# A change to a kernel

A Trainium2 kernel in Tile. Each change is traced through the code before it is run; then its result is given, and at the end why.

## The inputs

From the reference program:

~~~python
D_MODEL = 1024
BATCH = 1
SEQ = 2048
DEPTH = 1
DEC_BATCH = 1
DEC_SEQ = 512
PAST_LEN = 128
GRID_W = 64
D_MIX = D_MODEL
N_MIXERS = 4
GROUP_W = D_MIX // N_MIXERS
HEAD_DIM = 64
GROUP_HEADS = GROUP_W // HEAD_DIM
EPS = 1e-6
SGU_CHUNK = 128
DN_HEADS = GROUP_HEADS
DN_DK = HEAD_DIM
DN_DV = HEAD_DIM
DN_CHUNK = 64
CONV_K = 5
DN_CONV_CH = DN_HEADS * (2 * DN_DK + DN_DV)
ATT_HEADS = GROUP_HEADS
ATT_KV_HEADS = 2
ATT_QBLOCK = 128
ROPE_THETA = 10000.0
ROPE_AXIS_DIM = HEAD_DIM // 2
ROPE_FREQS = ROPE_AXIS_DIM // 2
POOL_WINDOWS = (2, 4, 8, 16)
POOL_GROUP = GROUP_W // len(POOL_WINDOWS)
IN_WIDTHS = (
    GROUP_W, GROUP_W, GROUP_W,
    DN_HEADS * DN_DK, DN_HEADS * DN_DK, DN_HEADS * DN_DV,
    DN_HEADS * DN_DV, 2 * DN_HEADS, 2 * DN_HEADS,
    ATT_HEADS * HEAD_DIM, ATT_KV_HEADS * HEAD_DIM,
    ATT_KV_HEADS * HEAD_DIM, ATT_HEADS * HEAD_DIM,
    GROUP_W, GROUP_W,
)
IN_COLS = sum(IN_WIDTHS)
kernel_name = "hybrid_parallel_group_encoder"
~~~

The reference program's inputs, by name, type and shape:

~~~text
x_prompt: float32 [1, 2048, 1024]
x_sample: float32 [1, 512, 1024]
norm_w: float32 [1, 1024]
w_in: float32 [1, 1024, 3088]
sgu_w: float32 [1, 4, 128, 128]
sgu_b: float32 [1, 4, 128]
conv_w: float32 [1, 5, 768]
a_log: float32 [1, 2, 4]
dt_bias: float32 [1, 2, 4]
dn_norm_w: float32 [1, 64]
q_norm_w: float32 [1, 64]
k_norm_w: float32 [1, 64]
pool_w: float32 [1, 4, 64, 64]
pool_scale: float32 [1, 256]
w_out: float32 [1, 1024, 1024]
~~~

## The kernel

This version passes the check below. Parts that the changes do not touch are left out, as marked.

~~~python
from contextlib import ExitStack
import concourse.bass as bass
import concourse.tile as tile
from concourse import mybir
from concourse._compat import with_exitstack
F32 = mybir.dt.float32
F16 = mybir.dt.float16
I32 = mybir.dt.int32
AF = mybir.ActivationFunctionType
ALU = mybir.AluOpType
AX = mybir.AxisListType
PSUM = bass.MemoryType.PSUM
DRAM = bass.MemoryType.DRAM
WS = 256.0
IWS = 1.0 / WS
MS = 1.0 / 16.0
EPS = 1e-6
KSC = 16.0
SSC = 8.0
DSC = 16.0
KNOW = False
EARLY = 4
RP = 500000
NAA = 3
MAGIC = float(0x5F3759DF)
class Trunk:
    BANKS = dict(A=("a0", "a1"), B=("b0", "b1"), C=("c",), D=("d0", "d1"), E=("e",),
                 S=("a0", "a1", "b1"), O=("b0",), M=("c", "d1", "d0"), X=("e",), P=("a0", "a1", "e"),
                 AA=("a0", "a1", "d0"), NA=("a0", "a1"), B0=("b0", "b1", "c", "e"), S0=("a0", "a1"), M0=("c", "b1"), X0=("e",),
                 M2=("c", "d1"), X1=("e", "d0"), X2=("e", "d0", "a0", "a1", "b1", "c"), S2=("a0", "a1", "b1"))
    def __init__(self, tc, NP, NS, ins, outs):
        self.tc, self.nc = tc, tc.nc
        self.I, self.O = ins, outs
        self.turn, self.pools = {}, []
        self.NP, self.NS = NP, NS
        self.T = NP + NS
        self.NB, self.NT = self.T // 512, self.T // 128
        self.seqs = [(0, NP), (NP, NS)]
        self.first = {s // 512 for s, n in self.seqs}
        self.last = {(s + n) // 512 - 1 for s, n in self.seqs}
    def rsqrt_pool(self, pool, y, x, shape, tag):
        G, V = self.nc.gpsimd, self.nc.vector
        t = pool.tile(shape, F32, tag=tag + "_t", name=tag + "_t", bufs=2)
        V.tensor_scalar(y.bitcast(I32), x.bitcast(I32), -0.5, MAGIC, op0=ALU.mult, op1=ALU.add)
        for _ in range(3):
            G.tensor_tensor(t, y, y, op=ALU.mult)
            G.tensor_tensor(t, t, x, op=ALU.mult)
            G.tensor_scalar(t, t, -0.5, 1.5, op0=ALU.mult, op1=ALU.add)
            G.tensor_tensor(y, t, y, op=ALU.mult)
    def rsqrt(self, pool, y, x, shape, tag):
        V = self.nc.vector
        t = pool.tile(shape, F32, tag=tag + "_t", name=tag + "_t", bufs=2)
        V.tensor_scalar(y.bitcast(I32), x.bitcast(I32), -0.5, MAGIC, op0=ALU.mult, op1=ALU.add)
        for _ in range(3):
            V.tensor_tensor(t, y, y, op=ALU.mult)
            V.scalar_tensor_tensor(t, t, -0.5, x, op0=ALU.mult, op1=ALU.mult)
            V.scalar_tensor_tensor(y, t, 1.5, y, op0=ALU.add, op1=ALU.mult)
    def pool(self, ctx, name, bufs=1, side="left"):
        p = ctx.enter_context(self.tc.tile_pool(name=name, bufs=bufs, side=side, reuse_waits="tile"))
        self.pools.append((name, p))
        return p
    def split3(self, parts, x, V=None):
        V = V or self.nc.vector
        for i, p in enumerate(parts):
            V.tensor_copy(p, x)
            if i < 2:
                V.tensor_tensor(x, x, p, op=ALU.subtract)
    def bank(self, tag, shape, name):
        g = self.BANKS[tag]
        self.turn[tag] = self.turn.get(tag, -1) + 1
        return self.ps.tile(shape, F32, tag=g[self.turn[tag] % len(g)], name=name, bufs=1)
    def split_w(self, pool, src, cols, tag, stage=None):
        nc = self.nc
        t = pool.tile([128, 2, 8, cols], F16, tag=tag, name=tag)
        for c in range(0, cols, 128):
            n = min(128, cols - c)
            w = self.stage() if stage is None else stage
            nc.sync.dma_start(w[:, :, :n], src[:, c:c + n].rearrange("(k p) c -> p k c", p=128))
            self.split_w_sb(t[:, :, :, c:c + n], w[:, :, :n])
        return t
    def stage(self):
        return self.st.tile([128, 8, 128], F32, tag="wst", name="wst")
    def split_w_sb(self, t, w):
        nc = self.nc
        nc.scalar.activation(t[:, 0], w, AF.Copy, scale=WS)
        nc.vector.scalar_tensor_tensor(t[:, 1], w, WS, t[:, 0], op0=ALU.mult, op1=ALU.subtract)
    def mm_fm(self, ps, w, x):
        pe = self.nc.tensor
        n = 0
        for k in range(8):
            for a, b in ((0, 0), (1, 0), (0, 1)):
                xk = x[k][:, b, :] if isinstance(x, list) else x[:, b, k, :]
                pe.matmul(ps, w[:, a, k, :], xk, start=n == 0, stop=n == 23)
                n += 1
    def mm_fm2(self, ps, w, x, mid=None):
        for k in range(8):
            for p, v in zip(ps, w):
                for i, (a, b) in enumerate(((0, 0), (1, 0), (0, 1))):
                    self.nc.tensor.matmul(p, v[:, a, k, :], x[k][:, b, :], start=k + i == 0, stop=k == 7 and i == 2)
            if mid and k == 3:
                mid()
    def consts(self, ctx):
        tc, nc, I = self.tc, self.nc, self.I
        self.cp = cp = self.pool(ctx, "const")
        self.nw = cp.tile([128, 8], F32, name="nw")
        self.ident = cp.tile([128, 128], F32, name="ident")
        self.ps = ctx.enter_context(tc.tile_pool(name="psum", bufs=1, space=PSUM))
        self.dram = ctx.enter_context(tc.tile_pool(name="dram", bufs=1, space=DRAM))
        NB, NT = self.NB, self.NT
        d = self.dram
        self.XS = [d.tile([128, 2, 8, 512], F16, name=f"xs{b}") for b in range(NB)]
        self.KX = [d.tile([4, 3, 64, 4, 2, 128], F16, name=f"kx{b}") for b in range(NB)]
        self.KV = [d.tile([4, 128, 512], F32, name=f"kv{b}") for b in range(NB)]
        self.MIX = [[d.tile([128, 2, 512], F16, name=f"mix{b}_{f}") for f in range(8)] for b in range(NB)]
        self.DG = [d.tile([128, 1024], F32, name=f"dg{b}") for b in range(NB)]
        self.XL = [d.tile([128, 1024], F32, name=f"xl{b}") for b in range(NB)]
        self.OD = [d.tile([128, 4, 256], F32, name=f"od{b}") for b in range(NB)]
        self.AT = [[d.tile([128, 2, 512], F16, name=f"at{t}_{i}") for i in range(2)] for t in range(NT)]
        self.SZ = [[d.tile([128, 512], F32, name=f"sz{b}_{f}") for f in range(4)] for b in range(NB)]
        self.QS = [d.tile([2, 4, 64, 512], F16, name=f"qs{b}") for b in range(NB)]
        self.KS = [d.tile([2, 2, 64, 512], F16, name=f"ks{b}") for b in range(NB)]
        self.TT = [[d.tile([128, 2, 512], F16, name=f"tt{t}_{i}") for i in range(2)] for t in range(NT)]
        self.DIF = [[d.tile([128, 512], F32, name=f"dif{b}_{f}") for f in range(2)] for b in range(NB)]
        self.MXD = [[d.tile([128, 512], F32, name=f"mxd{b}_{f}") for f in range(2)] for b in range(NB)]
        self.VT = [d.tile([128, 4, 260], F16, name=f"vt{b}") for b in range(NB)]
        self.LCJ = cp.tile([128, NT, 8], F32, name="lcj")
        self.C16 = cp.tile([128, NT, 3, 8], F16, name="c16")
        self.EG = [cp.tile([128, NT, 4], F32, name=f"eg{i}") for i in range(2)]
        self.NEG = [cp.tile([128, NT, 4], F32, name=f"neg{i}") for i in range(2)]
        self.KDS = [cp.tile([128, NT, 4], F32, name=f"kds{i}") for i in range(2)]
        self.EGT = cp.tile([128, NT, 8], F32, name="egt")
        self.RQK = cp.tile([128, NT, 8], F32, name="rqk")
    def load(self, name, shape, src=None, pool=None):
        t = (pool or self.cp).tile(shape, F32, tag=name, name=name)
        self.nc.sync.dma_start(t, self.I[name] if src is None else src)
        return t
    def late_consts(self, p):
        nc, I, cp = self.nc, self.I, self.cp
        load = lambda name, shape: self.load(name, shape, None, p)
        self.convw = load("convw", [128, 6, 5])
        self.ones2 = load("ones2", [128, 2])
# ... lines 142 to 144 left out
        for i, n in enumerate(("negf", "negb")):
            t = cp.tile([128, 128], F16, tag=n + "h", name=n)
            nc.gpsimd.dma_start(t, I[n])
            self.neg.append(t)
        self.id16 = cp.tile([128, 128], F16, name="id16")
        nc.vector.tensor_copy(self.id16, self.ident)
        self.dnw = cp.tile([128, 1], F32, name="dnw")
# ... lines 152 to 154 left out
        self.sel = cp.tile([24, 8], F16, name="sel")
        nc.gpsimd.dma_start(self.sel, I["sel"])
    def phase1(self):
        tc, nc, I = self.tc, self.nc, self.I
        V, A, G, PE = nc.vector, nc.scalar, nc.gpsimd, nc.tensor
        NB = self.NB
        with ExitStack() as ctx:
            P = lambda n, b: self.pool(ctx, n, b, "right")
            xp, ho, sp, rp = P("x1", 5), P("h1o", 1), P("s1", 2), P("raw", 2)
            wp, he, ep, gp = P("w1", 1), P("h1e", 1), P("e1", 2), P("gt", 1)
            W, C = {}, {}
            def get_w(c, stage=None):
                if c not in W:
                    if c == "tm":
                        W[c] = self.split_w(wp, I["wtm"], 400, "wtm")
                    else:
                        W[c] = self.split_w(wp, I["wg1"][:, c * 128:(c + 1) * 128], 128, f"w1_{c}", stage)
                return W[c]
            def sgu_consts():
                C["w"] = sgu = gp.tile([128, 4, 128], F32, name="sgu")
                nc.sync.dma_start(sgu, I["sguT"])
                C["b"] = sgb = gp.tile([128, 2, 128], F32, name="sgb")
                for h in range(4):
                    nc.sync.dma_start(sgb[(h % 2) * 64:(h % 2) * 64 + 64, h // 2, :],
                                      I["sgu_b"][h:h + 1, :].to_broadcast([64, 128]))
            raws, sums = {}, {}
            def row_sums(b):
                ss = sums[b] = sp.tile([128, 4], F32, tag="ssx", name="ssx")
                for tt in range(4):
                    t0 = b * 512 + tt * 128
                    xm = sp.tile([128, 1024], F32, tag="xm", name="xm")
                    nc.sync.dma_start(xm, I["x"][t0:t0 + 128, :])
                    A.activation(xm, xm, AF.Square, accum_out=ss[:, tt:tt + 1])
            def load_x(b):
                xt = []
                def load_xt(k):
                    if b == 0 and k > 4:
                        xk = ep.tile([128, 512], F32, tag="cv", name="xt") if k < 7 else \
                            ep.tile([128, 512], F32, tag="sq", name="xt", bufs=1)
                    else:
                        xk = xp.tile([128, 512], F32, tag="xt", name="xt")
                    nc.sync.dma_start(xk, I["xT"][k * 128:(k + 1) * 128, b * 512:(b + 1) * 512])
                    xt.append(xk)
                if b == 0:
                    r0 = rp.tile([128, 6, 516], F32, tag="raw", name="sq0")
                    x0 = rp.tile([128, 6, 516], F32, tag="raw", name="sq1")
                    sp_ = self.bank("D", [128, 4], "ss0")
                    for k in range(8):
# ... lines 203 to 210 left out
                        for tt in range(4):
                            PE.matmul(sp_[:, tt:tt + 1], sq[:, tt * 128:(tt + 1) * 128], self.ones[:, 0:1],
                                      start=k == 1 and tt == 0, stop=k == 7, skip_group_check=True)
                    nc.sync.dma_start(self.nw, I["norm_w"].rearrange("(k p) -> p k", p=128))
                    nc.sync.dma_start(self.ident, I["ident"])
                    get_w(0)
                    row_sums(1)
                    ss = sp.tile([128, 4], F32, tag="ss0", name="ss0")
                    V.tensor_scalar(ss, sp_, 1.0 / 1024.0, EPS, op0=ALU.mult, op1=ALU.add)
                else:
                    if b > 1:
                        row_sums(b)
                    for k in range(8):
                        load_xt(k)
                    ss = sums.pop(b)
                    V.tensor_scalar(ss, ss, 1.0 / 1024.0, EPS, op0=ALU.mult, op1=ALU.add)
                r = sp.tile([128, 4], F32, tag="rx", name="rx")
# ... lines 228 to 232 left out
                xs = (ho if b % 2 else he).tile([128, 2, 8, 512], F16, tag="xs", name="xs")
                for k in range(8):
# ... lines 235 to 237 left out
                    if k == 3:
                        C["stt"], C["act"] = stt.ins, act.ins
                    (V if b == 0 and k % 2 else G).tensor_tensor(xs[:, 1, k, :], xt[k], xs[:, 0, k, :], op=ALU.subtract)
                nc.sync.dma_start(self.XS[b], xs)
                return xs
            def conv(b):
# ... lines 244 to 246 left out
                for ct in range(6):
                    cv = ep.tile([128, 512], F32, tag="cv", name="cv")
# ... lines 249 to 252 left out
                    if ct < 4:
                        s, pair = 1 - ct // 2, ct % 2
                        dst = cv if s else ep.tile([128, 512], F32, tag=f"k{pair}", name="k", bufs=1)
                        A.activation(dst, cv, AF.Silu)
                        if not s:
                            keys.append(dst)
                        hl = ep.tile([128, 2, 512], F16, tag="hl", name="hl")
                        A.activation(hl[:, 0], dst, AF.Copy, scale=KSC)
                        V.scalar_tensor_tensor(hl[:, 1], dst, KSC, hl[:, 0], op0=ALU.mult, op1=ALU.subtract)
                        for par in range(2):
                            rows = slice(par * 64, par * 64 + 64)
                            for p in range(3):
                                nc.sync.dma_start(self.KX[b][:, p, :, par * 2 + pair, s, :].rearrange("t d f -> d t f"),
                                                  hl[rows, p % 2].rearrange("d (t f) -> d t f", t=4))
                        if not s:
                            continue
                        sq = ep.tile([128, 512], F32, tag="sq", name="sq", bufs=1)
# ... lines 270 to 273 left out
                    else:
                        v = ep.tile([128, 512], F32, tag=f"v{ct}", name="v", bufs=1)
                        C["silu"] = A.activation(v, cv, AF.Silu).ins
                        vs.append(v)
                x8 = ep.tile([128, 4, 8], F32, tag="x8", name="x8")
                V.tensor_scalar(x8[:, :, 4:8], sq_ps, EPS, None, op0=ALU.add)
                kv = ep.tile([128, 4, 2, 4, 64], F32, tag="kv", name="kv", bufs=1)
                heads = lambda x: x.rearrange("p (a b) d -> p a b d", a=2)
                turned = lambda x: x.rearrange("p b a d -> p a b d")
                def turn(t2, parts):
                    tp = self.bank("B", [128, 2, 2, 2, 64], "tp")
                    for i in range(2):
                        for pr in range(2):
                            tt = 2 * t2 + i
                            PE.transpose(tp[:, i, pr].rearrange("p a d -> p (a d)"),
                                         parts[pr][:, tt * 128:(tt + 1) * 128], self.ident)
                    return tp
                for t2 in range(2):
                    tp = turn(t2, keys)
                    sq = ep.tile([128, 2, 4, 64], F32, tag="sq", name="sqk", bufs=1)
# ... lines 294 to 302 left out
                vsc = ep.tile([128, 4, 4], F32, tag="vsc", name="vsc")
# ... lines 304 to 312 left out
            def qkv(b, xs):
                raw = rp.tile([128, 6, 516], F32, tag="raw", name="raw")
# ... lines 315 to 328 left out
            def tmajor(b, xs):
                w = get_w("tm")
                av = ep.tile([128, 4, 256], F32, tag="av", name="av", bufs=1)
                vt = ep.tile([128, 4, 2, 130], F16, tag="vt", name="vt", bufs=1)
# ... lines 333 to 350 left out
                sq = sp.tile([128, 16, 64], F32, tag="xm", name="sqa")
                A.activation(sq.rearrange("p a d -> p (a d)"), av.rearrange("p a d -> p (a d)"), AF.Square)
                s4 = sp.tile([128, 16], F32, tag="s4", name="s4")
                V.tensor_reduce(s4, sq, axis=AX.X, op=ALU.add)
                V.tensor_scalar(s4, s4, 1.0 / 64.0, EPS, op0=ALU.mult, op1=ALU.add)
                r4 = ep.tile([128, 16], F32, tag="r4", name="r4")
# ... lines 357 to 360 left out
            def sgu_mix(b, av):
                for ft in range(2):
                    mx = self.bank("D", [128, 4, 128], "mx")
                    for tt in range(4):
                        for hh in range(2):
                            h = 2 * ft + hh
                            PE.matmul(mx[hh * 64:(hh + 1) * 64, tt, :], av[:, tt, h * 64:(h + 1) * 64],
                                      C["w"][:, h, :], start=True, stop=True)
                    t1 = ep.tile([128, 4, 128], F32, tag="sq", name="t1", bufs=1)
                    V.tensor_tensor(t1, mx, C["b"][:, ft:ft + 1, :].to_broadcast([128, 4, 128]), op=ALU.add)
                    nc.sync.dma_start(self.MXD[b][ft], t1.rearrange("p t i -> p (t i)"))
            self.BA = gp.tile([128, self.NT, 16], F32, name="ba")
            self.ones = gp.tile([128, 128], F32, name="ones")
# ... lines 374 to 376 left out
            early = ho.tile([128, 2, 8, 512], F16, tag="xs", name="early").bitcast(F32).rearrange(
# ... lines 378 to 398 left out
    def gates(self, p):
        tc, nc, I = self.tc, self.nc, self.I
        V, A, G, PE = nc.vector, nc.scalar, nc.gpsimd, nc.tensor
# ... lines 402 to 404 left out
        T = lambda name, shape: p.tile(shape, F32, tag=name, name=name)
# ... lines 406 to 413 left out
        V.tensor_scalar(b, b, 1.0, None, op0=ALU.add)
# ... lines 415 to 417 left out
        V.tensor_tensor(xa, al, bc(dt), op=ALU.add)
        V.scalar_tensor_tensor(e, xa, -1.0, xa, op0=ALU.mult, op1=ALU.min)
        A.activation(e, e, AF.Exp)
        V.tensor_scalar(u, e, 1.0, None, op0=ALU.add)
        A.activation(l, u, AF.Ln)
        V.scalar_tensor_tensor(u, u, -1.0, e, op0=ALU.add, op1=ALU.subtract)
        V.tensor_tensor(l, l, u, op=ALU.subtract)
        V.scalar_tensor_tensor(l, xa, 0.0, l, op0=ALU.max, op1=ALU.add)
# ... lines 426 to 429 left out
        V.tensor_tensor(rk2, rk, rk, op=ALU.mult)
# ... lines 431 to 455 left out
    SRC = ("bz0", "bz1", "QA", "QB", "C", "D", "cz0", "cz1", "dz0", "dz1", "au0", "au1", "az0", "az1")
    def fold(self):
        nc, I, G, PE, A = self.nc, self.I, self.nc.gpsimd, self.nc.tensor, self.nc.scalar
        self.late = []
        self.W2, self.folded, self.nw2 = {}, {}, 0
        bd = self.wp.tile([128, 2, 128], F32, name="bd")
        G.memset(bd, 0.0)
        for g in range(4):
            r = slice((g % 2) * 64, (g % 2) * 64 + 64)
            nc.sync.dma_start(bd[r, g // 2, r], I["pool_w"][g])
        self.bd = bd
    def weights(self, *names):
        nc, I, PE, A = self.nc, self.I, self.nc.tensor, self.nc.scalar
# ... lines 469 to 475 left out
        for n in names:
            self.W2[n] = self.wp.tile([128, 2, 8, 128], F16, tag=f"w2_{self.nw2 % 5}", name="w2")
# ... lines 478 to 494 left out
    def phase2(self, names, ep, shared, after=None):
        tc, nc, I = self.tc, self.nc, self.I
        V, A, G, PE = nc.vector, nc.scalar, nc.gpsimd, nc.tensor
        NB, W = self.NB, self.W2
        second = "QA" not in names
        tags = "A" if shared else "X"
        if not second:
            wp = self.wp
            qw = wp.tile([128, 4], F32, name="qw")
# ... lines 504 to 506 left out
            pedge = wp.tile([128, 2, 2, 8], F32, name="pedge")
            nc.sync.dma_start(pedge, I["pedge"])
            pinv = wp.tile([128, 2], F32, name="pinv")
            nc.sync.dma_start(pinv, I["pinv"])
            rexp, blk = [], wp.tile([128, 8], F32, name="blk")
            nc.sync.dma_start(blk, I["blk"])
            for h in (4, 2):
                rexp.append(wp.tile([3 * h, 128], F16, name=f"rexp{h}"))
                nc.gpsimd.dma_start(rexp[-1], I[f"rexp{h}"])
            self.psc = wp.tile([128, 2], F32, name="psc")
            nc.sync.dma_start(self.psc, I["pool_scale"].rearrange("(f p) -> p f", p=128))
        def tmp(name, bufs=4):
            return ep.tile([128, 528], F32, tag="tmp", name=name, bufs=bufs)
        def tmp512(name):
            return tmp(name, 4)[:, 0:512]
        pools = {}
        def gate(n, xs, dst, tags):
            acc = self.bank(tags, [128, 512], "accz")
            self.mm_fm(acc, W[n], xs)
            A.activation(dst, acc, AF.Tanh, scale=0.5 * IWS)
            V.scalar_tensor_tensor(dst, dst, 1.0, acc, op0=ALU.add, op1=ALU.mult)
        def norm_sums(sq, h):
            sb = self.bank("NA", [128, 512], "ssp")
            for tt in range(4):
                PE.matmul(sb[:, tt * h:tt * h + h], sq[:, tt * 128:tt * 128 + 128], blk[:, 0:4] if h == 4 else blk[:, 4:6],
                          start=True, stop=True)
            s = ep.tile([128, 4, h], F32, tag=f"s{h}", name="s")
            V.tensor_scalar(s.rearrange("p t h -> p (t h)"), sb[:, 0:4 * h], 1.0 / 64.0, EPS, op0=ALU.mult, op1=ALU.add)
            r = ep.tile([128, 4, h], F32, tag=f"r{h}", name="r")
            self.rsqrt_pool(ep, r, s, [128, 4, h], f"r{h}")
            r16 = ep.tile([128, 4, 3, h], F16, tag=f"r16{h}", name="r16")
            self.split3([r16[:, :, i, :] for i in range(3)], r, G)
            return r16
        def norm_turn(r16, h):
            sb = self.bank("NA", [128, 512], "turned")
            for tt in range(4):
                PE.matmul(sb[0:3 * h, tt * 128:tt * 128 + 128], r16[:, tt].rearrange("p i h -> p (i h)"), self.id16,
                          start=True, stop=True)
            rt = ep.tile([12, 512], F16, tag="rt16", name="rt16", bufs=1)
            A.activation(rt[0:3 * h], sb[0:3 * h, :], AF.Copy)
            return rt
        def norm_spread(rt, h):
            rb = self.bank("NA", [128, 512], "rb")
            PE.matmul(rb, rexp[0 if h == 4 else 1], rt[0:3 * h], start=True, stop=True)
            return rb
# ... lines 552 to 557 left out
                def add(o, i, r, a, c, w):
                    n = 512 + 2 * w
                    j = 8 - w
                    G.tensor_tensor(o[r, j:j + n], i[r, j - a:j - a + n], i[r, j + c:j + c + n], op=ALU.add)
# ... lines 562 to 580 left out
        def store_qk(dst, s):
            if s.shape[2] == 2:
                for half in range(2):
                    for hl in range(2):
                        nc.sync.dma_start(dst[hl, :, half * 32:half * 32 + 32, :], s[:, hl, half, :])
            else:
                for half in range(2):
                    for hl in range(2):
                        nc.sync.dma_start(dst[hl, :, half * 32:half * 32 + 32, :], s[half * 64:half * 64 + 64, hl, 0, :])
        def rope_q(b, a, c, cs):
# ... lines 591 to 597 left out
            s = ep.tile([128, 2, 2, 512], F16, tag="qk16", name="q16", bufs=1)
# ... lines 599 to 602 left out
        def finish_k(b, kt, ks, rt, cs):
            with tc.high_priority(offset=4000000):
                rb = norm_spread(rt, 2)
                V.scalar_tensor_tensor(kt, kt, qw[:, 2:3], rb, op0=ALU.mult, op1=ALU.mult)
                V.scalar_tensor_tensor(ks, ks, qw[:, 3:4], rb, op0=ALU.mult, op1=ALU.mult)
            G.tensor_tensor(kt, kt, cs[:, 0], op=ALU.mult)
            G.tensor_tensor(ks, ks, cs[:, 1], op=ALU.mult)
            G.tensor_tensor(kt, kt, ks, op=ALU.add)
            s = ep.tile([128, 2, 2, 512], F16, tag="qk16", name="k16", bufs=1)[:, :, 0:1]
            A.activation(s[:, 0, 0], kt, AF.Copy)
            G.tensor_tensor(s[:, 1, 0], kt, s[:, 0, 0], op=ALU.subtract)
            store_qk(self.KS[b], s)
        late = self.late
        for b in range(NB):
# ... lines 617 to 619 left out
            for k in range(8):
                x = self.xp.tile([128, 2, 512], F16, tag="xs2", name="xs2", bufs=8)
# ... lines 622 to 650 left out
            def col(n):
                acc = self.bank("AA" if b < NAA else "A", [128, 512], "accq")
                self.mm_fm(acc, W[n], xs)
                return acc
            raw = [ep.tile([128, 528], F32, tag=f"raw{f}", name="rawp") for f in range(2)]
            q = [ep.tile([128, 512], F32, tag=f"q{i}", name="q", bufs=1) for i in range(2)]
            kt, ks = [ep.tile([128, 512], F32, tag=f"k{i}", name="k", bufs=1) for i in range(2)]
# ... lines 658 to 673 left out
            def turn():
                with urgent():
                    mid["r"] = norm_turn(rq, 4)
# ... lines 677 to 692 left out
            cs = ep.tile([128, 2, 512], F32, tag="cs", name="cs", bufs=1)
            nc.sync.dma_start(cs, I["rope"][:, :, t0:t0 + 512])
            rope_q(b, q[0], q[1], cs)
            def k_sums(st={}, a=(b, kt, ks), sqk=sqk, cs=cs):
                with urgent():
                    st["r"] = norm_sums(sqk, 2)
                def turn():
                    with urgent():
                        st["r"] = norm_turn(st["r"], 2)
                late.extend([turn, lambda: finish_k(*a, st["r"], cs)])
# ... lines 703 to 719 left out
    def phase3(self, kp, ap, post):
        tc, nc, I = self.tc, self.nc, self.I
        V, A, G, PE, NB = nc.vector, nc.scalar, nc.gpsimd, nc.tensor, self.NB
        with ExitStack() as ctx:
            wp, ep = self.pool(ctx, "wo"), self.pool(ctx, "e3", 2, "right")
            wo = []
            for k in range(8):
                t = wp.tile([128, 2, 1024], F16, name=f"wo{k}")
# ... lines 728 to 732 left out
            def w0(b):
                return "0" if b == 0 else "2" if b == self.NB - 1 else ""
            def load_q(b, h):
                qa = ap.tile([128, 512], F16, tag="qa", name="qa")
                qb = ap.tile([65, 512], F16, tag="qb", name="qb")
                for i in range(2):
                    nc.sync.dma_start(qa[i * 64:i * 64 + 64, :], self.QS[b][0, h])
                nc.sync.dma_start(qb[0:64, :], self.QS[b][1, h])
                return qa, qb
            def row_max(seq, b, h):
# ... lines 743 to 746 left out
                mm = ap.tile([128, 4, nsc], F32, tag="mm", name="mm")
# ... lines 748 to 754 left out
                m16 = ap.tile([128, 4], F16, tag="m16", name="m16")
# ... lines 756 to 762 left out
            def attn(seq, b, h, nxt):
                s0, n, KA, KB, vt = seq
                nst, kv = n // 128, h // 2
                if h == 0:
                    ocs[b] = ap.tile([128, 4, 4, 64], F32, tag="oc", name="oc")
                oc = ocs[b]
                qa, qb = qs.pop((b, h))
                O = self.bank("O", [128, 4, 65], "O")
                for st in range(nst):
# ... lines 772 to 775 left out
                    e = ap.tile([128, 512], F32, tag="e", name="e", bufs=4)
                    A.activation(e, sp, AF.Exp)
                    next(nxt, None)
                    p = ap.tile([128, 2, 512], F16, tag="p", name="p", bufs=6)
# ... lines 780 to 787 left out
                rd = ap.tile([128, 4, 1], F32, tag="rd", name="rd")
# ... lines 789 to 794 left out
                for f in range(2):
                    sz = ap.tile([128, 512], F32, tag="sz3", name="sz3")
# ... lines 797 to 803 left out
            def outproj(b):
                mix = []
                for f in range(8):
                    m = ep.tile([128, 2, 512], F16, tag="mx3", name="mx3", bufs=16)
                    nc.sync.dma_start(m, self.MIX[b][f])
                    mix.append(m)
                for tt in range(4):
                    t0 = b * 512 + tt * 128
                    xr = ep.tile([128, 1024], F32, tag="xr", name="xr")
                    nc.sync.dma_start(xr, I["x"][t0:t0 + 128, :])
                    y = ep.tile([128, 1024], F32, tag="y", name="y")
# ... lines 815 to 826 left out
            def load_kv(s0, n):
                KA, KB = [], []
                vt = kp.tile([128, n // 512, 4, 2, 130], F16, tag=f"vt{s0}", name="vt3")
                for b in range(n // 512):
                    nc.sync.dma_start(vt[:, b].rearrange("p t k d -> p t (k d)"), self.VT[s0 // 512 + b])
                for kv in range(2):
                    ka = kp.tile([128, n], F16, tag=f"ka{s0}{kv}", name="ka")
                    kb = kp.tile([65, n], F16, tag=f"kb{s0}{kv}", name="kb")
# ... lines 835 to 845 left out
            for s0, n in self.seqs:
                if True:
                    seq = load_kv(s0, n)
                work += [(seq, b, h) for b in range(s0 // 512, (s0 + n) // 512) for h in range(4)]
            with tc.high_priority(offset=2000000):
                for _ in row_max(*work[0]):
                    pass
            for i, w in enumerate(work):
                with tc.high_priority(offset=2000000):
                    attn(*w, row_max(*work[i + 1]) if i + 1 < len(work) else iter(()))
                if w[2] == 3:
                    with tc.high_priority(offset=3000000):
                        post(w[1])
                    outproj(w[1])
    def run(self):
        tc = self.tc
        self.ropeng = tc.nc.gpsimd
        with ExitStack() as ctx:
            self.consts(ctx)
            self.st = self.pool(ctx, "wst", 2, "right")
            with ExitStack() as c1:
                self.wp = self.pool(c1, "w2", 1, "right")
                self.xp = self.pool(c1, "x2", 1, "right")
                self.phase1()
                with ExitStack() as c2:
                    ep = self.pool(c2, "e2", 2, "right")
                    rp = self.pool(c2, "dr", 1, "right")
                    fp = self.pool(c2, "df"), self.pool(c2, "dq")
                    self.phase2(("QA", "QB", "C", "D", "E"), ep, True)
                    with tc.high_priority(offset=3000000):
                        post = self.deltanet(fp, rp)
                    n = ("az0", "au0", "az1", "au1", "dz0")
# ... lines 878 to 881 left out
                po = self.pool(ctx, "post")
                with ExitStack() as c2, tc.high_priority(offset=1000000):
                    ep = self.pool(c2, "e4", 1, "right")
                    n = ("dz1", "cz0", "cz1", "bz0", "bz1")
                    self.weights(*n)
                    self.phase2(n, ep, False)
            self.phase3(kp, ap, lambda b: post(po, b))
    def front(self, dp, dq):
        nc = self.nc
        V, A, G, PE = nc.vector, nc.scalar, nc.gpsimd, nc.tensor
        TTs = [dp.tile([128, 8, 128], F32, name=f"tt{d}") for d in range(2)]
        Tns = [dp.tile([128, 8, 64], F32, name=f"tn{d}") for d in range(2)]
# ... lines 894 to 896 left out
        def pre(t):
            grp = "B" if done else "B0"
            kx, ky = [dq.tile([128, 4, 2, 128], F16, tag=f"kx{i}", name="kx", bufs=2) for i in range(2)]
# ... lines 900 to 902 left out
            if t % 4 == 0:
# ... lines 904 to 907 left out
                st["ct"] = dq.tile([24, 512], F16, tag="ct", name="ct", bufs=1)
# ... lines 909 to 911 left out
            for d in range(2):
                gp = self.bank(grp, [128, 4, 128], "gp")
                PE.matmul(gp, self.id16, self.neg[d].unsqueeze(1).to_broadcast([128, 4, 128]), start=True, stop=False,
                          skip_group_check=True)
                dt = dq.tile([128, 4, 128], F32, tag="dt", name="dt", bufs=3)
                for u in range(4):
                    PE.matmul(gp[:, u, :], self.sel[:, d * 4 + u:d * 4 + u + 1].to_broadcast([24, 128]), ct,
                              start=False, stop=True, skip_group_check=True)
                for u in range(4):
                    A.activation(dt[:, u, :], gp[:, u, :], AF.Exp, bias=self.LCJ[:, t, d * 4 + u:d * 4 + u + 1])
                dts.append(dt)
            for d in range(2):
                nls.append(dp.tile([128, 4, 128], F32, tag="nl", name="nl", bufs=8 + 2 * EARLY))
            for par in range(2):
                kk = self.bank(grp, [128, 2, 2, 128], "kk")
                for pr in range(2):
                    for x in (kx, ky):
                        PE.matmul(kk[:, pr].rearrange("p s f -> p (s f)"), kx[:, par * 2 + pr, 0, :],
                                  x[:, par * 2 + pr].rearrange("p s f -> p (s f)"), start=x is kx, stop=x is ky)
                us = slice(par * 2, par * 2 + 2)
                for d in range(2):
# ... lines 933 to 936 left out
            for d in range(2):
                nl = nls[d]
                dg = dq.tile([128, 4, 32], F32, tag="dg", name="dg", bufs=2)
# ... lines 940 to 947 left out
                at = dq.tile([128, 2, 512], F16, tag="at16", name="at16", bufs=2)
# ... lines 949 to 952 left out
        def lanes(tds):
            L = len(tds) * 16
            b = tds[0][0] // 4
            done.append(b)
            nf = dp.tile([128, 1056], F32, tag="lnl", name="lnl", bufs=1)
            xf = dp.tile([128, 1056], F32, tag="lx", name="lx", bufs=1)
            sq = lambda t: t[:, 0:1024].rearrange("p (a b) -> p a b", b=32)
            halves = lambda t: t.rearrange("p (h x) -> p h x", x=528)[:, :, 0:512].rearrange(
                "p h (a b) -> p h a b", b=32)[:, :, :, 0:16]
            nl, xt, nh, xh = sq(nf), sq(xf), halves(nf), halves(xf)
# ... lines 963 to 965 left out
            def dot(out, x, y, shape):
                tmp = dp.tile([128, 1024], F32, tag="ltmp", name="ltmp", bufs=1)
                n = shape[1] * shape[2] * shape[3]
                t = tmp[:, 0:n].rearrange("p (a b c) -> p a b c", a=shape[1], b=shape[2])
                V.tensor_tensor(t, x.to_broadcast(shape), y.to_broadcast(shape), op=ALU.mult)
                V.tensor_reduce(out, t, axis=AX.X, op=ALU.add)
# ... lines 972 to 980 left out
        def levels(t, d):
            nls = [st.pop((t + j, d)) for j in range(2)]
            TT, Tn = TTs[d], Tns[d]
            at = lambda j, rows, cols: nls[j // 4][rows, j % 4, cols]
            d32 = dp.tile([128, 8, 32], F32, tag=f"d32{d}", name="d32", bufs=1)
            for j in range(2):
# ... lines 987 to 989 left out
            if d == 0:
                tnd = dp.tile([128, 8, 32], F32, tag="tnd", name="tnd", bufs=1)
# ... lines 992 to 1000 left out
            P = d
            for j in range(2):
                B = 2 * P + j
# ... lines 1004 to 1006 left out
            z1 = dp.tile([128, 8, 64], F32, tag=f"z{d}", name="z1", bufs=1)[:, :, 0:32]
# ... lines 1008 to 1032 left out
            z2 = dp.tile([128, 8, 64], F32, tag=f"z{d}", name="z2", bufs=1)
# ... lines 1034 to 1042 left out
            t16 = dp.tile([128, 2, 8, 128], F16, tag="tt16", name="tt16", bufs=1)
# ... lines 1044 to 1048 left out
    def recurrence(self, dp):
        nc = self.nc
        V, A, G, PE = nc.vector, nc.scalar, nc.gpsimd, nc.tensor
        S = {}
        done = {}
        def rec(t, d, seq):
            b, tt = t // 4, t % 4
            kx = dp.tile([128, 4, 2, 128], F16, tag="kx3", name="kx3", bufs=2)
            nc.sync.dma_start(kx.rearrange("p h s f -> p (h s f)"),
                              self.KX[b][tt, 0:2].rearrange("p d h s f -> (p d) (h s f)"))
            kv = dp.tile([128, 2, 4, 64], F32, tag="kv2", name="kv2", bufs=2)
            nc.sync.dma_start(kv.rearrange("p s h d -> p (s h d)"), self.KV[b][tt])
            at, TT = [dp.tile([128, 2, 4, 128], F16, tag=n, name=n, bufs=2) for n in ("at2", "tt2")]
# ... lines 1062 to 1064 left out
            k16 = dp.tile([128, 2, 4, 2, 64], F16, tag="kd16", name="kd16", bufs=2)
# ... lines 1066 to 1068 left out
            G.tensor_tensor(k16[:, 1], kv[:, 0].unsqueeze(2).to_broadcast([128, 4, 2, 64]), k16[:, 0], op=ALU.subtract)
            s = S.get((seq, d))
            up = self.bank("D", [128, 512], "up")
            ks = up.rearrange("p (q h d) -> p q h d", q=2, h=4)
            o = dp.tile([128, 4, 64], F32, tag="o", name="o", bufs=3)
            PAIRS = ((0, 0), (0, 1), (1, 0))
            each = lambda x: x.unsqueeze(2).to_broadcast([128, 4, 64])
            s2 = dp.tile([128, 4, 64], F32, tag=f"S{d}", name="S", bufs=2)
            if s is not None:
                s16 = dp.tile([128, 2, 4, 64], F16, tag=f"s16{d}", name="s16", bufs=1)
                A.activation(s16[:, 0], s, AF.Copy, scale=SSC)
                V.scalar_tensor_tensor(s16[:, 1], s, SSC, s16[:, 0], op0=ALU.mult, op1=ALU.subtract)
                for q in range(2):
                    for h in range(4):
                        for i in range(2):
                            PE.matmul(ks[:, q, h, :], kx[:, h, q, :], s16[:, i, h, :], start=i == 0, stop=i == 1)
                V.tensor_tensor(o, ks[:, 0], each(self.NEG[d][:, t, :]), op=ALU.mult)
                V.tensor_tensor(kv[:, 1], o, kv[:, 1], op=ALU.add)
                V.tensor_tensor(o, ks[:, 1], each(self.EG[d][:, t, :]), op=ALU.mult)
                G.tensor_tensor(s2, s, each(self.EGT[:, t, d * 4:d * 4 + 4]), op=ALU.mult)
            r = kv[:, 1]
            r16, v16 = [dp.tile([128, 2, 4, 64], F16, tag=n, name=n, bufs=2) for n in ("r16", "v16")]
            A.activation(r16[:, 0], r, AF.Copy, scale=DSC)
            V.scalar_tensor_tensor(r16[:, 1], r, DSC, r16[:, 0], op0=ALU.mult, op1=ALU.subtract)
            av, su = ks[:, 0], ks[:, 1]
            for h in range(4):
                for n, (a, c) in enumerate(PAIRS):
# ... lines 1096 to 1098 left out
            for h in range(4):
                for n, (a, c) in enumerate(PAIRS):
                    PE.matmul(su[:, h, :], k16[:, a, h].rearrange("p i d -> p (i d)"), v16[:, c, h, :], start=n == 0, stop=n == 2)
            if s is not None:
                V.scalar_tensor_tensor(s2, su, 1.0 / DSC ** 2, s2, op0=ALU.mult, op1=ALU.add)
            else:
                V.tensor_scalar(s2, su, 1.0 / DSC ** 2, None, op0=ALU.mult)
            S[seq, d] = s2
            for h in range(4):
                for n, (a, c) in enumerate(PAIRS):
                    PE.matmul(av[:, h, :], at[:, a, h, :], v16[:, c, h, :], start=n == 0, stop=n == 2)
            if s is not None:
                V.scalar_tensor_tensor(o, av, 1.0 / DSC, o, op0=ALU.mult, op1=ALU.add)
            else:
                V.tensor_scalar(o, av, 1.0 / DSC, None, op0=ALU.mult)
            second = t in done
            if second:
                ol = dp.tile([128, 4, 64], F32, tag="ol", name="ol", bufs=1)
# ... lines 1117 to 1121 left out
        def post(dp, b):
            ob = dp.tile([128, 4, 4, 64], F32, tag="ob", name="ob", bufs=1)
            nc.sync.dma_start(ob.rearrange("p t h d -> p t (h d)"), self.OD[b])
            m = dp.tile([128, 4, 4], F32, tag="om", name="om", bufs=2)
            for i in range(2):
                sq = dp.tile([128, 8, 64], F32, tag="szb", name="osq", bufs=1)
# ... lines 1128 to 1133 left out
            s = dp.tile([128, 4, 4], F32, tag="os", name="os", bufs=2)
            self.rsqrt(dp, s, m, [128, 4, 4], "os")
            V.tensor_tensor(s, s, rq, op=ALU.mult)
            ob3 = ob.rearrange("p t h d -> p (t h) d")
            G.tensor_tensor(ob3, ob3, s.rearrange("p t h -> p (t h)").unsqueeze(2).to_broadcast([128, 16, 64]), op=ALU.mult)
            for f in range(2):
                sz = dp.tile([128, 512], F32, tag="szb", name="szb", bufs=1)
# ... lines 1141 to 1145 left out
                V.scalar_tensor_tensor(sz, tp, self.dnw, sz, op0=ALU.mult, op1=ALU.mult)
                self.store_mix(dp, b, 2 + f, sz, 2.0 ** -9)
        return rec, post
    def deltanet(self, fp, rp):
        tc = self.tc
        pre, lanes, levels = self.front(*fp)
        step, post = self.recurrence(rp)
        order, recs = [], []
        for q, (s0, n) in enumerate(self.seqs):
            k, b0 = n // 512, s0 // 512
            lo, hi = 0, k - 1
            while lo <= hi:
                order.append(b0 + lo)
                if hi != lo:
                    order.append(b0 + hi)
                lo, hi = lo + 1, hi - 1
            f = [(4 * b0 + i, 0, q) for i in range(4 * k)]
            r = [(4 * b0 + i, 1, q) for i in range(4 * k - 1, -1, -1)]
            recs += [f, r]
        ready = set()
        for t in range(4):
            pre(4 * order[0] + t)
        for i, b in enumerate(order):
            tds = [(4 * b + t, d) for t in range(4) for d in range(2)]
            lanes(tds)
            nxt = list(range(4 * order[i + 1], 4 * order[i + 1] + 4)) if i + 1 < len(order) else []
            for t, m in ((0, EARLY), (2, 4)):
                while nxt and len(nxt) > 4 - m:
                    pre(nxt.pop(0))
                for d in range(2):
                    levels(4 * b + t, d)
            ready.add(b)
            go = True
            while go:
                go = False
                for r in recs:
                    if r and r[0][0] // 4 in ready:
                        with tc.high_priority(offset=RP) if r[0][1] and not r[0][2] else ExitStack():
                            step(*r.pop(0))
                        go = True
        return post
    def store_mix(self, pool, b, f, y, scale, shared=False):
        nc = self.nc
        if shared:
            m = pool.tile([128, 2, 2, 512], F16, tag="qk16", name="mixs", bufs=1)[:, 0]
        else:
            m = pool.tile([128, 2, 512], F16, tag="mixs", name="mixs", bufs=2)
        nc.scalar.activation(m[:, 0], y, AF.Copy, scale=scale * MS)
        nc.vector.scalar_tensor_tensor(m[:, 1], y, scale * MS, m[:, 0], op0=ALU.mult, op1=ALU.subtract)
        nc.sync.dma_start(self.MIX[b][f], m)
def host_arrays(np, inp):
    g = {k: np.asarray(v) for k, v in inp.items()}
    xp, xs = g["x_prompt"][0], g["x_sample"][0]
    NP, NS = xp.shape[0], xs.shape[0]
# ... lines 1200 to 1228 left out
    out["dn_norm_w"] = g["dn_norm_w"][0]
    qx = lambda part: np.concatenate([h * 64 + a * 32 + part * 16 + np.arange(16) for h in range(4) for a in range(2)])
    cat = [W["bz"], W["cq"][:, qx(0)], W["cq"][:, qx(1)], W["ck"][:, qx(0)[:64]], W["ck"][:, qx(1)[:64]], W["cz"], W["dz"], W["au"], W["az"]]
    out["wg2"] = np.concatenate(cat, 1)
    out["wdxT"] = W["dx"].T
    out["pool_w"], out["pool_scale"] = g["pool_w"][0], g["pool_scale"][0]
    qn, kn = g["q_norm_w"][0], g["k_norm_w"][0]
    wcol = lambda v, part: v[qx(part) % 64]
    k0, k1 = (wcol(kn, i)[:64] for i in range(2))
    out["qkw"] = np.stack([wcol(qn, 0), wcol(qn, 1), np.concatenate([k0, k1]), np.concatenate([k1, k0])], 1)
# ... lines 1239 to 1249 left out
    out["rexp4"] = np.tile(blk[:, 0:4].T, (3, 1))
    out["rexp2"] = np.tile(blk[:, 4:6].T, (3, 1))
    out["sel"] = np.tile(np.eye(8, dtype=f4), (3, 1))
# ... lines 1253 to 1256 left out
    ang = np.tile(ang.reshape(32, n), (4, 1))
# ... lines 1258 to 1260 left out
def kernel(**inputs):
# ... lines 1262 to 1266 left out
    NP, NS, arrays = host_arrays(np, inputs)
    nc = _bacc.Bacc("TRN2", target_bir_lowering=False, num_devices=1)
    ins = {k: nc.dram_tensor("in_" + k, a.shape, _mybir.dt.from_np(a.dtype), kind="ExternalInput").ap()
           for k, a in arrays.items()}
    outs = [nc.dram_tensor(n, (s, 1024), F32, kind="ExternalOutput").ap() for n, s in (("y_prompt", NP), ("y_sample", NS))]
    with _tile.TileContext(nc, schedule_with_timeline_sim=True) as tc:
        Trunk(tc, NP, NS, ins, outs).run()
    r = _run(nc, [{"in_" + k: a for k, a in arrays.items()}], core_ids=[0])
    return tuple(r.results[0][n].reshape(1, -1, 1024) for n in ("y_prompt", "y_sample"))
~~~

## The check

Each version is built for the chip and then run in the instruction-level simulator with its race detector on. The run must end, and the outputs must be finite and agree with the reference within bounds. A version can fail by a data race, a semaphore race, a deadlock, NaN or inf, wrong values, a read of memory that it has not written, or a refusal by the build. The simulator fills memory that was never written with NaN and refuses most reads of bytes that still belong to an earlier tile. Tile gives a tile its slot at its first write; tiles of one tag take their slots in the order in which the code first writes them, while other ready work may be reordered; a deadlock over slots is found when the kernel is built.

## Change 1, to the kernel above

~~~diff
--- before.py
+++ after.py
@@ -20,7 +20,6 @@
 DSC = 16.0
 KNOW = False
 EARLY = 4
-RP = 500000
 NAA = 3
 MAGIC = float(0x5F3759DF)
 class Trunk:
@@ -1073,7 +1072,8 @@
             o = dp.tile([128, 4, 64], F32, tag="o", name="o", bufs=3)
             PAIRS = ((0, 0), (0, 1), (1, 0))
             each = lambda x: x.unsqueeze(2).to_broadcast([128, 4, 64])
-            s2 = dp.tile([128, 4, 64], F32, tag=f"S{d}", name="S", bufs=2)
+            if s is None:
+                S[seq, d] = dp.tile([128, 4, 64], F32, tag=f"S{seq}{d}", name="S", bufs=1)
             if s is not None:
                 s16 = dp.tile([128, 2, 4, 64], F16, tag=f"s16{d}", name="s16", bufs=1)
                 A.activation(s16[:, 0], s, AF.Copy, scale=SSC)
@@ -1085,7 +1085,7 @@
                 V.tensor_tensor(o, ks[:, 0], each(self.NEG[d][:, t, :]), op=ALU.mult)
                 V.tensor_tensor(kv[:, 1], o, kv[:, 1], op=ALU.add)
                 V.tensor_tensor(o, ks[:, 1], each(self.EG[d][:, t, :]), op=ALU.mult)
-                G.tensor_tensor(s2, s, each(self.EGT[:, t, d * 4:d * 4 + 4]), op=ALU.mult)
+                G.tensor_tensor(s, s, each(self.EGT[:, t, d * 4:d * 4 + 4]), op=ALU.mult)
             r = kv[:, 1]
             r16, v16 = [dp.tile([128, 2, 4, 64], F16, tag=n, name=n, bufs=2) for n in ("r16", "v16")]
             A.activation(r16[:, 0], r, AF.Copy, scale=DSC)
@@ -1100,10 +1100,9 @@
                 for n, (a, c) in enumerate(PAIRS):
                     PE.matmul(su[:, h, :], k16[:, a, h].rearrange("p i d -> p (i d)"), v16[:, c, h, :], start=n == 0, stop=n == 2)
             if s is not None:
-                V.scalar_tensor_tensor(s2, su, 1.0 / DSC ** 2, s2, op0=ALU.mult, op1=ALU.add)
+                V.scalar_tensor_tensor(s, su, 1.0 / DSC ** 2, s, op0=ALU.mult, op1=ALU.add)
             else:
-                V.tensor_scalar(s2, su, 1.0 / DSC ** 2, None, op0=ALU.mult)
-            S[seq, d] = s2
+                V.tensor_scalar(S[seq, d], su, 1.0 / DSC ** 2, None, op0=ALU.mult)
             for h in range(4):
                 for n, (a, c) in enumerate(PAIRS):
                     PE.matmul(av[:, h, :], at[:, a, h, :], v16[:, c, h, :], start=n == 0, stop=n == 2)
@@ -1175,14 +1174,12 @@
                 for d in range(2):
                     levels(4 * b + t, d)
             ready.add(b)
-            go = True
-            while go:
-                go = False
-                for r in recs:
-                    if r and r[0][0] // 4 in ready:
-                        with tc.high_priority(offset=RP) if r[0][1] and not r[0][2] else ExitStack():
-                            step(*r.pop(0))
-                        go = True
+            while True:
+                go = [r for r in recs if r and r[0][0] // 4 in ready]
+                if len(go) <= (i == len(order) - 2):
+                    break
+                for r in sorted(go, key=lambda r: -len(r))[:2] if i == len(order) - 1 else go:
+                    step(*r.pop(0))
         return post
     def store_mix(self, pool, b, f, y, scale, shared=False):
         nc = self.nc
~~~

### Trace

1. The hunks in order.
- Hunk 1 removes the constant `RP`.
- Hunk 2 replaces the per-step tile `s2` (tag `S{d}`, bufs=2) with one tile per `(seq, d)`, tag `S{seq}{d}`, bufs=1, made when `s is None`.
- Hunk 3 makes the GpSimd decay in place: `G.tensor_tensor(s, s, ...)`.
- Hunk 4 makes the Vector update in place on `s`. The first step writes `S[seq, d]`, and `S[seq, d] = s2` goes.
- Hunk 5 rewrites the loop that issues `step`, and drops `high_priority(offset=RP)`. It touches the order of tiles in tags kx3, kv2, at2, tt2, kd16, r16, v16, o, s16{d}, ol, the PSUM banks d0/d1, and the DRAM tiles `OD`.

2. Is `RP` still used? Its only printed use was the `high_priority(offset=RP)` line, which hunk 5 removes. Parts of rec and run are left out, so a use there cannot be seen. Nothing printed names it after the change.

3. Who writes the state before its first read? `s = S.get((seq, d))` runs before the new `if s is None` line. On the first step `s` stays None locally, the `s is not None` branches are skipped, and `V.tensor_scalar(S[seq, d], su, ...)` writes all of [128, 4, 64]. The second step gets that tile from `S.get`. Its first read is `A.activation(s16[:, 0], s, ...)`, which comes after a full write. The tags are S00, S01, S10, S11, four distinct names with one tile each, so no tile waits on another for a slot.

4. Does the in-place decay spoil a read of the old state? The printed readers of `s` in a step are `A.activation(s16[:, 0], s, ...)` and `V.scalar_tensor_tensor(s16[:, 1], s, SSC, ...)`, both traced before the GpSimd line. The matmuls into `ks` read `s16`, not `s`. Tile tracks write-after-read on the tile, so the GpSimd write waits for the Scalar and Vector reads. Next, `V.scalar_tensor_tensor(s, su, 1.0 / DSC ** 2, s, ...)` reads the decayed `s` and adds `su`, a read-after-write that Tile also tracks. The value is s·EGT + su/256, the same as `s2` held before. Lines 1096 to 1098 and 1117 to 1121 are left out; no printed line reads `s` after the decay except the update.

5. Are the operands legal? The GpSimd instruction reads `s` and `EGT` in SBUF and writes `s` in SBUF, with no PSUM operand. Input and output overlap exactly, element for element. The Vector update has one PSUM input, `su`, and one SBUF input, `s`. All start at partition 0.

6. Space. Each state tile is 4·64·4 = 1024 bytes per partition. Before: two tags × 2 slots = 4096 bytes. After: four tags × 1 slot = 4096 bytes. The pool `dr` keeps its size. The four tiles stay live until their last access, inside the pool's life.

7. The issue loop by hand. NP = 2048 and NS = 512, so `seqs` = [(0, 2048), (2048, 512)]. `order` = [0, 3, 1, 2, 4], length 5. The lists are f0 = tiles 0..15, r0 = 15..0, f1 = 16..19, r1 = 19..16. The break test is `len(go) <= (i == 3)`.
- i=0, ready {0}: go = [f0]; 1 <= 0 is false. f0 steps 0,1,2,3; its head 4 is block 1; go is empty; break.
- i=1, ready {0,3}: r0 steps 15,14,13,12; head 11 is block 2; break.
- i=2, ready {0,3,1}: f0 steps 4..7; head 8 is block 2; break.
- i=3, ready adds 2: the threshold is 1. go = [f0, r0] with 8 and 12 entries. Eight rounds: f0 steps 8..15, r0 steps 11..4. Then go = [r0], 1 <= 1, break, with r0 holding 3,2,1,0.
- i=4, ready adds 4: the threshold is 0. The lengths are r0=4, f1=4, r1=4, and the sort is stable. Round 1 takes r0(3), f1(16). Lengths 3,3,4: r1(19), r0(2). Lengths 2,3,3: f1(17), r1(18). Lengths 2,2,2: r0(1), f1(18). Lengths 1,1,2: r1(17), r0(0). Lengths 0,1,1: f1(19), r1(16). go is empty; break.
All 40 steps are issued, and each list keeps its own order. `sorted` makes a new outer list of the same inner lists, so `r.pop(0)` consumes the real ones.

8. Why the tag had to change, and whether it now holds. In i=4, r0 (seq 0, d=1) interleaves with r1 (seq 1, d=1). Their states now sit in S01 and S11, separate slots. Tag `s161` (bufs=1) is shared by both, but each `s16` is written and read within a single step, so the next one waits only for matmuls already traced. The same holds for kx3, kv2, at2, tt2, kd16, r16, v16 and o: every printed use ends inside the step that made the tile. No slot cycle forms among them.

9. Does the new order change which direction is second for a tile? `second = t in done` is set by trace order. Sequence 0: tiles 0..7 are forward first, then reverse, as before. Tiles 15..12 are reverse first. In i=3 the order is f8, r11, f9, r10, f10, r9, f11, r8, as before. Sequence 1, old order: f16, r19, f17, r18, f18, r17, f19, r16. The new order projected on sequence 1 is f16, r19, f17, r18, f18, r17, f19, r16, identical. `done` is keyed by t, and the lines that use `ol` and `OD` are left out; their inputs per tile are unchanged.

10. The four delayed steps r0(3..0) now come after `lanes` and `levels` of block 4. They read `KX[0]`, `KV[0]` and per-tile DRAM tiles of block 0, which are distinct from block 4's. `TT` and `AT` are allocated per t, so block 4's front does not overwrite them. `NEG`, `EG` and `EGT` are indexed by t. `post` reads `OD[b]` in phase3, traced after deltanet returns.

11. PSUM. `self.bank("D", ...)` alternates d0 and d1 by turn, bufs=1 per tag. At i=4 the front uses B banks in `pre`; all `pre` calls for block 4 happen during i=3. The banks of `levels` are left out. Each `up` is fully consumed within its step, so moving steps changes only which of d0/d1 a step gets. Each accumulation group in `up` starts with `start=True` and finishes before the next group opens, unchanged by the diff.

12. The removed priority. `high_priority(offset=RP)` only moved the reverse steps of sequence 0 in the scheduler's heap. It carried no wait; the dependencies come from tile access history. Tiles of one tag are still first written in code order, and step 8 shows that order is executable in sequence.

13. Weighing. No fault appeared. The riskiest new access is the in-place GpSimd write `G.tensor_tensor(s, s, ...)` against the Scalar and Vector reads that build `s16`; it is closed because both reads are traced earlier on the same tile and Tile orders the write behind them. First reads of the state are covered by `V.tensor_scalar(S[seq, d], su, ...)`. What remains is a slot deadlock from the new order with phase2 or through lines left out, which is possible but not shown. The version should pass.

Verdict before the run: it passes the check (chance of passing: 88 in 100).

### Result

The version passed the check.

## Why change 1 passed

A near version deadlocked:

~~~text
DeadlockException: Deadlock detected!
Tile ol_11003 (needed by I-11004, InstDMACopy from kernel.py::1116) is waiting for a slot of tag 'ol' (without tag= or offset=, a tile's tag is its name) of pool 'dr' (bufs=1); all of that tag's slots are held by ol_10751.
Tile S_10683 (needed by I-10706, InstTensorTensor from kernel.py::1087) is waiting for a slot of tag 'S1' of pool 'dr' (bufs=2); all of that tag's slots are held by S_10477, S_10623.
Tile up_10850 (needed by I-10856, InstMatmult from kernel.py::1083) is waiting for a slot of tag 'd0' of pool 'psum' (bufs=1); all of that tag's slots are held by up_10681.
[cut]
~~~

From that version to this one:

~~~diff
--- before.py
+++ after.py
@@ -1073,5 +1073,6 @@
             PAIRS = ((0, 0), (0, 1), (1, 0))
             each = lambda x: x.unsqueeze(2).to_broadcast([128, 4, 64])
-            s2 = dp.tile([128, 4, 64], F32, tag=f"S{d}", name="S", bufs=2)
+            if s is None:
+                S[seq, d] = dp.tile([128, 4, 64], F32, tag=f"S{seq}{d}", name="S", bufs=1)
             if s is not None:
                 s16 = dp.tile([128, 2, 4, 64], F16, tag=f"s16{d}", name="s16", bufs=1)
@@ -1085,5 +1086,5 @@
                 V.tensor_tensor(kv[:, 1], o, kv[:, 1], op=ALU.add)
                 V.tensor_tensor(o, ks[:, 1], each(self.EG[d][:, t, :]), op=ALU.mult)
-                G.tensor_tensor(s2, s, each(self.EGT[:, t, d * 4:d * 4 + 4]), op=ALU.mult)
+                G.tensor_tensor(s, s, each(self.EGT[:, t, d * 4:d * 4 + 4]), op=ALU.mult)
             r = kv[:, 1]
             r16, v16 = [dp.tile([128, 2, 4, 64], F16, tag=n, name=n, bufs=2) for n in ("r16", "v16")]
@@ -1100,8 +1101,7 @@
                     PE.matmul(su[:, h, :], k16[:, a, h].rearrange("p i d -> p (i d)"), v16[:, c, h, :], start=n == 0, stop=n == 2)
             if s is not None:
-                V.scalar_tensor_tensor(s2, su, 1.0 / DSC ** 2, s2, op0=ALU.mult, op1=ALU.add)
+                V.scalar_tensor_tensor(s, su, 1.0 / DSC ** 2, s, op0=ALU.mult, op1=ALU.add)
             else:
-                V.tensor_scalar(s2, su, 1.0 / DSC ** 2, None, op0=ALU.mult)
-            S[seq, d] = s2
+                V.tensor_scalar(S[seq, d], su, 1.0 / DSC ** 2, None, op0=ALU.mult)
             for h in range(4):
                 for n, (a, c) in enumerate(PAIRS):
~~~

The riskiest place is the new issue loop. At the last block, `sorted(go, key=lambda r: -len(r))[:2]` interleaves the four held-back reverse steps of sequence 0 (tiles 3 to 0) with the reverse steps of sequence 1. Two d=1 states are then live together.

The deciding rule comes from the code and the check: a tile keeps its slot until its last access, and tiles of one tag are first written in code order. With `tag=f"S{d}"` and `bufs=2`, each step writes a new `s2` while its old `s` is still held. With two chains in tag `S1`, the two old states fill both slots and the new one needs a third.

The message shows this: `S_10683`, needed by the `InstTensorTensor` I-10706, waits for tag 'S1', held by `S_10477` and `S_10623`. By the issue order of step 7, the first step to meet two live `S1` states is r0(2): the slots hold its own old `s`, written by r0(3), and the state of sequence 1, written by r1(19). The waits on 'ol' and 'd0' likely follow from it. The build found the deadlock, so no program reached a chip.

The line `tag=f"S{seq}{d}", name="S", bufs=1`, made once per chain and updated in place with `G.tensor_tensor(s, s, ...)`, never asks for a second slot. In the original kernel the old loop drained r0 before block 4, so `S1` held one chain at a time. The chip was not run.

The trace in hindsight. The forecast was right. Step 8 decided it: r0 and r1 interleave at i=4, and their states sit in separate tags S01 and S11. It did not count the three slots the old tag would have needed; the near version's message supplies that. The orders in steps 7 and 9 and the 4096 bytes in step 6 recount correctly. One clause of step 11 is wrong: `nxt` is empty at i=4, so no `pre` runs there, as the rest of that sentence says. Step 2 rested on left-out parts of rec and run, step 4 on left-out lines of rec, step 9 on the unseen `ol` and `OD` lines, and step 11 on the unseen banks of `levels`. The pass settles the doubts on `RP` and on a slot deadlock with phase2, since either would have stopped the build.

To carry over. When a change interleaves recurrence chains whose state tiles share a tag, count the states live at once plus the new one being written against `bufs`. A tag per chain with an in-place update removes that count.
